# A change to a kernel

A Trainium2 kernel in Tile. Each change is traced through the code before it is run; then its result is given, and at the end why.

## The inputs

From the reference program:

~~~python
D_MODEL = 1024
BATCH = 1
SEQ = 256
DEPTH = 2
GRID_W = 64
CTX_LEN = 256
N_MIXERS = 3
N_CONV_LAYERS = (DEPTH + 2) // N_MIXERS
N_RET_LAYERS = (DEPTH + 1) // N_MIXERS
N_ATT_LAYERS = DEPTH // N_MIXERS
CONV_WIDTH = 31
RET_HEADS = 4
RET_QK_DIM = D_MODEL // RET_HEADS
RET_V_DIM = 2 * D_MODEL // RET_HEADS
RET_CHUNK = 128
ATT_Q_HEADS = 16
ATT_KV_HEADS = 4
ATT_HEAD_DIM = 64
ATT_WINDOW = 128
ATT_BLOCK = 128
FFN_HIDDEN = -(-8 * D_MODEL // (3 * 256)) * 256
ROPE_BASE = 10000.0
NORM_EPS = 1e-6
NEG_INF = -1e30
kernel_name = 'hybrid_conv_retention_swa_dit'
_drawn_inputs = setup_inputs
def setup_inputs(seed: int = 0) -> dict:
    key = jax.random.key(seed)
    ks = iter(jax.random.split(key, 32))
    nrm = lambda shape, scale: jax.random.normal(next(ks), shape, jnp.float32) * scale
    D = D_MODEL
    ret_proj = 2 * RET_HEADS * RET_QK_DIM + 2 * RET_HEADS * RET_V_DIM
    att_proj = (ATT_Q_HEADS + 2 * ATT_KV_HEADS) * ATT_HEAD_DIM
    gam = 1.0 - np.exp(np.linspace(np.log(1.0 / 32), np.log(1.0 / 512), RET_HEADS))
    dec_logit = jnp.asarray(np.log(gam / (1.0 - gam)), jnp.float32)
    return {
        'x': nrm((BATCH, SEQ, D), 1.0),
        'c': nrm((BATCH, D), 1.0),
        'ctx': nrm((BATCH, CTX_LEN, D), 1.0),
        'c_ctx': nrm((D,), 1.0),
        'ada_w': nrm((DEPTH, D, 6 * D), 0.5 * D ** -0.5),
        'ada_b': nrm((DEPTH, 6 * D), 0.01),
        'norm_mix': 1.0 + nrm((DEPTH, D), 0.02),
        'norm_ffn': 1.0 + nrm((DEPTH, D), 0.02),
        'conv_w1': nrm((N_CONV_LAYERS, D, 2 * D), D ** -0.5),
        'conv_b1': nrm((N_CONV_LAYERS, 2 * D), 0.01),
        'conv_dw': nrm((N_CONV_LAYERS, CONV_WIDTH, D), CONV_WIDTH ** -0.5),
        'conv_dw_b': nrm((N_CONV_LAYERS, D), 0.01),
        'conv_norm': 1.0 + nrm((N_CONV_LAYERS, D), 0.02),
        'conv_w2': nrm((N_CONV_LAYERS, D, D), D ** -0.5),
        'ret_w_in': nrm((N_RET_LAYERS, D, ret_proj), D ** -0.5),
        'ret_decay_f': dec_logit[None] + nrm((N_RET_LAYERS, RET_HEADS), 0.1),
        'ret_decay_b': dec_logit[None] + nrm((N_RET_LAYERS, RET_HEADS), 0.1),
        'ret_w_out': nrm((N_RET_LAYERS, RET_HEADS * RET_V_DIM, D), (RET_HEADS * RET_V_DIM) ** -0.5),
        'att_w_qkv': nrm((N_ATT_LAYERS, D, att_proj), D ** -0.5),
        'att_q_norm': 1.0 + nrm((N_ATT_LAYERS, ATT_HEAD_DIM), 0.02),
        'att_k_norm': 1.0 + nrm((N_ATT_LAYERS, ATT_HEAD_DIM), 0.02),
        'att_sink': nrm((N_ATT_LAYERS, ATT_Q_HEADS), 0.5),
        'att_w_o': nrm((N_ATT_LAYERS, ATT_Q_HEADS * ATT_HEAD_DIM, D), (ATT_Q_HEADS * ATT_HEAD_DIM) ** -0.5),
        'ffn_w_gu': nrm((DEPTH, D, 2 * FFN_HIDDEN), D ** -0.5),
        'ffn_w_down': nrm((DEPTH, FFN_HIDDEN, D), FFN_HIDDEN ** -0.5),
    }
def setup_inputs(seed=0):
    import zlib
    import numpy as np
    out = dict(_drawn_inputs(seed))
    spreads = {}
    factors = {'ada_b': 3.517,
     'norm_mix': 6.812,
     'norm_ffn': 6.538,
     'conv_b1': 8.0,
     'conv_dw_b': 8.0,
     'conv_norm': 8.0}
    for name, (base, spread) in spreads.items():
        noise = np.random.default_rng([zlib.crc32(name.encode()), seed]).standard_normal(out[name].shape)
        drawn = base * np.exp(spread * noise) if base else spread * noise
        out[name] = jnp.asarray(drawn.astype(out[name].dtype))
    for name, factor in factors.items():
        out[name] = (out[name] * factor).astype(out[name].dtype)
    return out
~~~

## The kernel

This version passes the check below.

~~~python
from contextlib import ExitStack
import numpy as np
import concourse.bass as bass
from concourse import mybir
from concourse._compat import with_exitstack
F32 = mybir.dt.float32
F32R = mybir.dt.float32r
I32 = mybir.dt.int32
AF = mybir.ActivationFunctionType
ALU = mybir.AluOpType
PSUM = bass.MemoryType.PSUM
P = 128
D = 1024
KC = D // P
TOK = 256
TAPS = 31
PAD = TAPS // 2
HID = 2816
HC = HID // P
HEADS = 4
DK = 256
DV = 512
EPS = 1e-6
CST_W = 292
_SM = {}
_o = 0
for _n, _w in (("cT", 256), ("ab", 96), ("ng", 32), ("b1", 16), ("dw", KC * TAPS), ("dwb", 8),
               ("cn", 8), ("dec", 8)):
    _SM[_n] = (_o, _o + _w)
    _o += _w
SMALL_W = _o
ADA_PAIRS = [(f, 8 + f) for f in range(8)]
ADA_PAIRS += [(16 + 2 * i, 17 + 2 * i) for i in range(4)]
ADA_PAIRS += [(24 + f, 32 + f) for f in range(8)]
K_PAIRS = 2
GROUPS = [0, 3, 3, 3, 3, 3, 5, 5]
POOL = [7, 7, 7, 7, 7, 7, 6, 5]
MAXG = 5
LATE = (5, 6, 7)
GLU_DVE = (7,)
FIRST = 18
CUT = 7
LO_DVE = (2, 3, 4, 5, 6, 7)
MEAN_AT = 4
Z4 = 1
WSPLIT = 4
K4 = 5
YW = TOK + 2 * PAD
FILL = [0, 0, 0, 0, 0, 0, 2, 2]
T2 = 5
@with_exitstack
def trunk_kernel(ctx: ExitStack, tc, x_in, ctx_in, cond, small, consts, rope, dist, ada, adat,
                 w1a, w1b, dwd, w2, gu0, dn0, dn0l, wqk, wv, wg, wo, gu1, dn1, out):
    nc = tc.nc
    cp = ctx.enter_context(tc.tile_pool(name="cp", bufs=1))
    wp = ctx.enter_context(tc.tile_pool(name="wp", bufs=3))
    pA = ctx.enter_context(tc.tile_pool(name="pA", bufs=1))
    sp = ctx.enter_context(tc.tile_pool(name="sp", bufs=2))
    ps = ctx.enter_context(tc.tile_pool(name="ps", bufs=1, space=PSUM))
    pss = ExitStack()
    psa = pss.enter_context(tc.tile_pool(name="psa", bufs=1, space=PSUM))
    acc_pool = [psa, 4]
    def acc(name):
        return acc_pool[0].tile([P, 512], F32, tag="acc", name=name, bufs=acc_pool[1])
    def aux(name):
        return ps.tile([P, 512], F32, tag="aux", name=name, bufs=2)
    one = cp.tile([P, 1], F32, name="one")
    nc.gpsimd.memset(one, 1.0)
    tabl = cp.tile([P, 1], F32, name="tabl")
    nc.scalar.activation(tabl, one, AF.Silu)
    sm = cp.tile([P, SMALL_W], F32, name="sm")
    nc.scalar.dma_start(sm, small)
    cst = cp.tile([P, CST_W], F32, name="cst")
    nc.scalar.dma_start(cst, consts)
    ident = cst[:, 0:128]
    sel = cst[:, 128:130]
    neg_mean0 = cst[:, 130:258]
    mean32 = cst[:, 258:290]
    sel2 = cst[:, 290:292]
    def smc(n):
        a, b = _SM[n]
        return sm[:, a:b]
    res = cp.tile([P, 4, D], F32, name="res")
    def load_tokens(src, t0):
        for t in range(2):
            nc.sync.dma_start(res[:, t0 + t, :], src[t * P:(t + 1) * P, :])
    load_tokens(x_in, 0)
    mods = [cp.tile([P, 48, 2], F32, name=f"mods{l}") for l in range(2)]
    modA = [[cp.tile([P, KC, 2], F32, name=f"modA{l}{j}") for j in range(2)] for l in range(2)]
    ab = smc("ab").rearrange("p (l c) -> p l c", l=2)
    ng = smc("ng").rearrange("p (l c) -> p l c", l=4)
    csil = cp.tile([P, KC, 32], F32, name="csil")
    nc.scalar.activation(csil.rearrange("p k c -> p (k c)"), smc("cT"), AF.Silu)
    pin = tc.keep_in_program_order
    def load(src, n=2048, name="w", also=lambda i: None):
        raw = wp.tile([P, 2048], F32, tag="raw", name="raw_" + name)
        also(nc.sync.dma_start(raw[:, :n], src))
        return raw
    def split_hi(raw, n, name, also=lambda i: None):
        out_ = []
        for c in range(0, n, 1024):
            m = min(1024, n - c)
            hi = wp.tile([P, 1024], F32R, tag="wh", name="wh_" + name, bufs=WSPLIT)
            lo = wp.tile([P, 1024], F32R, tag="wl", name="wl_" + name, bufs=WSPLIT)
            also(nc.scalar.activation(hi[:, :m], raw[:, c:c + m], AF.Copy))
            out_.append((hi, lo))
        return out_
    def split_lo(raw, n, parts, eng=None, also=lambda i: None):
        for i, (hi, lo) in enumerate(parts):
            c = 1024 * i
            m = min(1024, n - c)
            also((eng or nc.vector).tensor_tensor(lo[:, :m], raw[:, c:c + m], hi[:, :m].bitcast(F32), op=ALU.subtract))
    def weights(src, n=2048, name="w", also=lambda i: None):
        raw = load(src, n, name)
        parts = split_hi(raw, n, name, also)
        split_lo(raw, n, parts, None, also)
        return parts
    def kview(ws, width):
        per_ = 1024 // width
        def at(k, c=slice(0, None)):
            w = ws[k // per_]
            o = (k % per_) * width
            stop = width if c.stop is None else c.stop
            return w[0][:, o + c.start:o + stop], w[1][:, o + c.start:o + stop]
        return at
    def mm3(o, a, b, first, last, also=lambda i: None):
        also(nc.tensor.matmul(o, a[0], b[0], start=first, stop=False))
        also(nc.tensor.matmul(o, a[0], b[1], start=False, stop=False))
        also(nc.tensor.matmul(o, a[1], b[0], start=False, stop=last))
    def rsqrt(a, y, shape):
        i1 = sp.tile(shape, I32, tag="rs_i", name="rs_i")
        nh = sp.tile(shape, F32, tag="rs_h", name="rs_h")
        tt = sp.tile(shape, F32, tag="rs_t", name="rs_t")
        nc.vector.tensor_scalar(i1, a.bitcast(I32), 1, None, op0=ALU.arith_shift_right)
        nc.vector.tensor_scalar(y.bitcast(I32), i1, -1.0, 1597463007.0, op0=ALU.mult, op1=ALU.add)
        nc.vector.tensor_scalar(nh, a, -0.5, None, op0=ALU.mult)
        for _ in range(3):
            nc.vector.tensor_tensor(tt, y, y, op=ALU.mult)
            nc.vector.tensor_tensor(tt, tt, nh, op=ALU.mult)
            nc.vector.scalar_tensor_tensor(y, tt, 1.5, y, op0=ALU.add, op1=ALU.mult)
    ada_k4 = [False]
    def ada_load(i):
        if ada_k4[0] and i % 2:
            raw = [sp.tile([P, 1024], F32, tag="k4", name=f"raw_ada{i}", bufs=K4) for _ in range(2)]
            for hf in range(2):
                nc.sync.dma_start(raw[hf], ada[i, :, 1024 * hf:1024 * hf + 1024])
        else:
            r = load(ada[i], name=f"ada{i}")
            raw = [r[:, 0:1024], r[:, 1024:2048]]
        return [r.rearrange("p (k c) -> p k c", c=256) for r in raw]
    def ada_block(i, raw=None):
        raw = ada_load(i) if raw is None else raw
        pa = aux(f"ada{i}")
        for k in range(KC):
            j = k % 4
            nc.tensor.matmul(pa[32 * j:32 * j + 32, 0:256], csil[:, k, :], raw[k // 4][:, j, :],
                             start=(k < 4), stop=(k >= 4))
        sb = sp.tile([P, 256], F32, tag="adasb", name="adasb")
        nc.scalar.activation(sb, pa[:, 0:256], AF.Copy)
        for h in range(2):
            nc.tensor.matmul(pa[:, 256 + 2 * h:258 + 2 * h], sb[:, 128 * h:128 * h + 128], sel,
                             start=True, stop=True)
        for h in range(2):
            c = ADA_PAIRS[i][h]
            nc.scalar.activation(mods[0][:, c, :], pa[:, 256 + 2 * h:258 + 2 * h], AF.Identity,
                                 bias=ab[:, 0, c:c + 1])
    def mod_scale(l, j, f0=0, f1=KC):
        c = 8 if j == 0 else 32
        g = ng[:, 2 * l + j, f0:f1].unsqueeze(2).to_broadcast([P, f1 - f0, 2])
        nc.vector.scalar_tensor_tensor(modA[l][j][:, f0:f1, :], mods[l][:, c + f0:c + f1, :], 1.0, g,
                                       op0=ALU.add, op1=ALU.mult)
    def mod_AB(l, j, f, s):
        c = (0 if j == 0 else 24) + f
        return modA[l][j][:, f, s:s + 1], mods[l][:, c, s:s + 1]
    dr = ctx.enter_context(tc.tile_pool(name="dr", bufs=1, space=bass.MemoryType.DRAM))
    gate_rows = {}
    def gate_to_rows(l, j):
        c = 16 if j == 0 else 40
        pt = aux(f"gr{l}{j}")
        cs = sp.tile([P, 2, KC], F32, tag="gcs", name="gcs")
        nc.scalar.activation(cs, mods[l][:, c:c + KC, :].rearrange("p c s -> p s c"), AF.Copy)
        nc.tensor.transpose(pt[0:16, 0:P], cs.rearrange("p s c -> p (s c)"), ident)
        sb = sp.tile([16, P], F32, tag="grow", name="grow")
        nc.scalar.activation(sb, pt[0:16, 0:P], AF.Copy)
        d = dr.tile([2, D], F32, name=f"grd{l}{j}")
        nc.sync.dma_start(d.rearrange("s (c p) -> (s c) p", p=P), sb)
        gate_rows[l, j] = d
    def gate_bc(l, j, s):
        g = sp.tile([P, D], F32, tag="k4", name=f"gate{l}{j}{s}", bufs=K4)
        nc.sync.dma_start(g, gate_rows[l, j][s:s + 1, :].to_broadcast([P, D]))
        return g
    def normed(tiles, xt=None):
        n = len(tiles)
        outs = [xt[:, i, :] if xt is not None else sp.tile([P, D], F32, tag="k4", name="xn", bufs=K4)
                for i in range(n)]
        ss = sp.tile([P, n], F32, tag="ss", name="ss")
        for i, t in enumerate(tiles):
            nc.scalar.activation(outs[i], res[:, t, :], AF.Square, accum_out=ss[:, i:i + 1])
        a = sp.tile([P, n], F32, tag="rs_a", name="rs_a")
        rstd = sp.tile([P, n], F32, tag="rstd", name="rstd")
        nc.vector.tensor_scalar(a, ss, 1.0 / D, EPS, op0=ALU.mult, op1=ALU.add)
        rsqrt(a, rstd, [P, n])
        for i, t in enumerate(tiles):
            nc.vector.tensor_scalar(outs[i], res[:, t, :], rstd[:, i:i + 1], None, op0=ALU.mult)
        return outs
    def new_act(pool, name):
        return (pool.tile([P, KC, 512], F32R, tag="ah", name="ah_" + name),
                pool.tile([P, KC, 512], F32R, tag="al", name="al_" + name))
    def t2(name):
        return sp.tile([P, 512], F32, tag="t2", name=name, bufs=T2)
    def split_to(hi, lo, t):
        nc.vector.tensor_copy(hi, t)
        nc.vector.tensor_tensor(lo, t, hi.bitcast(F32), op=ALU.subtract)
    def norm(l, j, s, tiles, h, c0):
        xs = normed(tiles)
        w = P * len(tiles)
        fb = 512 // w
        for f0 in range(0, KC, fb):
            pt = aux(f"tr{l}{j}{s}").rearrange("p (f t) -> p f t", f=fb)
            for fi in range(fb):
                for i, xn in enumerate(xs):
                    nc.tensor.transpose(pt[:, fi, P * i:P * i + P], xn[:, P * (f0 + fi):P * (f0 + fi + 1)], ident)
            t = t2("tmod").rearrange("p (f t) -> p f t", f=fb)
            for fi in range(fb):
                A, B = mod_AB(l, j, f0 + fi, s)
                nc.scalar.activation(t[:, fi, :], pt[:, fi, :], AF.Identity, scale=A, bias=B)
            split_to(h[0][:, f0:f0 + fb, c0:c0 + w], h[1][:, f0:f0 + fb, c0:c0 + w], t)
    def residual(t, n, pacc, gate):
        tmp = t2("rtmp")
        sl = slice(512 * n, 512 * n + 512)
        nc.vector.tensor_tensor(tmp, pacc, gate[:, sl], op=ALU.mult)
        nc.vector.tensor_tensor(res[:, t, sl], res[:, t, sl], tmp, op=ALU.add)
    cvs = ExitStack()
    cv = cvs.enter_context(tc.tile_pool(name="cv", bufs=1))
    h = new_act(pA, "h0")
    load_tokens(ctx_in, 2)
    ada0 = ada_load(0)
    xn4 = cv.tile([P, 4, D], F32, tag="big", name="xn4")
    xs = normed([0, 1], xn4[:, 0:2, :]) + normed([2, 3], xn4[:, 2:4, :])
    b1 = smc("b1")
    dw = smc("dw").rearrange("p (c t) -> p c t", c=KC)
    dwb = smc("dwb")
    cn = smc("cn")
    pa0 = [(acc(f"a{p}"), acc(f"g{p}")) for p in range(K_PAIRS)]
    for f in range(KC):
        ada_block(f, ada0 if f == 0 else None)
        mod_scale(0, 0, f, f + 1)
        pt = aux("tr_start")
        for i in range(4):
            nc.tensor.transpose(pt[:, P * i:P * i + P], xs[i][:, P * f:P * f + P], ident)
        t = t2("tmod")
        for s in range(2):
            A, B = mod_AB(0, 0, f, s)
            nc.scalar.activation(t[:, TOK * s:TOK * s + TOK], pt[:, TOK * s:TOK * s + TOK], AF.Identity,
                                 scale=A, bias=B)
        split_to(h[0][:, f, :], h[1][:, f, :], t)
        wh, wl = weights(w1a[f], n=256 * K_PAIRS, name=f"w1a{f}")[0]
        for p in range(K_PAIRS):
            for g in range(2):
                c = slice(256 * p + 128 * g, 256 * p + 128 * g + 128)
                mm3(pa0[p][g], (wh[:, c], wl[:, c]), (h[0][:, f, :], h[1][:, f, :]), f == 0, f == KC - 1)
    yc = cv.tile([P, KC, 512], F32, tag="big", name="yc")
    def glu_gate(ch, pg):
        sg = cv.tile([P, 512], F32, tag="sg", name="sg", bufs=1)
        pin(nc.scalar.activation(sg, pg, AF.Sigmoid, bias=b1[:, KC + ch:KC + ch + 1]))
        return sg.rearrange("p (s t) -> p s t", s=2)
    def glu(ch, pa, sg):
        y = cv.tile([P, 2, YW], F32, tag="y", name="y", bufs=4)
        nc.gpsimd.memset(y[:, :, 0:PAD], 0.0)
        nc.gpsimd.memset(y[:, :, PAD + TOK:], 0.0)
        yv = y[:, :, PAD:PAD + TOK]
        av = pa.rearrange("p (s t) -> p s t", s=2)
        if ch in GLU_DVE:
            pin(nc.vector.scalar_tensor_tensor(yv, av, b1[:, ch:ch + 1], sg, op0=ALU.add, op1=ALU.mult))
        else:
            pin(nc.scalar.activation(yv, av, AF.Identity, bias=b1[:, ch:ch + 1]))
            pin(nc.gpsimd.tensor_tensor(yv, yv, sg, op=ALU.mult))
        return y
    def shifted(ch, y):
        yd = dr.tile([4, 32, 2 * YW], F32, name=f"yd{ch}")
        nc.sync.dma_start(yd.rearrange("q c t -> (q c) t"), y.rearrange("p s t -> p (s t)"))
        n = GROUPS[ch]
        dg = cv.tile([P, MAXG, 4, 32], F32, tag="dg", name="dg", bufs=2)
        nc.sync.dma_start(dg[:, :n], dwd[:, ch, :n])
        z4 = cv.tile([P, 4, 2 * YW], F32, tag="z4", name="z4", bufs=Z4)
        w = 2 * YW - 3
        for s in range(4):
            nc.sync.dma_start(z4[32 * s:32 * s + 32, :, 0:w], yd[:, :, s:s + w].rearrange("q c t -> c q t"))
        return z4, dg
    def dwconv_pe(ch, zd):
        cb = psa.tile([P, 512], F32, tag="cv", name=f"cv{ch}", bufs=2)
        n = GROUPS[ch]
        for g in range(n):
            z4, dg = zd
            for q in range(4):
                m = z4[:, q, :].rearrange("p (s t) -> p s t", s=2)[:, :, 4 * g:4 * g + TOK]
                pin(nc.tensor.matmul(cb[32 * q:32 * q + 32, :], dg[:, g, q, :], m,
                                     start=(g == 0), stop=(g == n - 1)))
        return cb
    def tap(ch, y, j):
        return y[:, :, j:j + TOK], dw[:, ch, j:j + 1]
    def dwconv_pool(ch, y, negm0):
        pacc = cv.tile([P, 2, TOK], F32, tag="pacc", name="pacc", bufs=3)
        a, w = tap(ch, y, TAPS - 1)
        pin(nc.scalar.activation(pacc, a, AF.Identity, scale=w, bias=dwb[:, ch:ch + 1]))
        for j in range(TAPS - POOL[ch], TAPS - 1):
            a, w = tap(ch, y, j)
            pr = cv.tile([P, 2, TOK], F32, tag="pr", name="pr", bufs=3)
            pin(nc.scalar.activation(pr, a, AF.Copy, scale=w))
            pin(nc.gpsimd.tensor_tensor(pacc, pacc, pr, op=ALU.add))
        if negm0 is not None:
            pin(nc.gpsimd.tensor_tensor(pacc, pacc, negm0.rearrange("p (s t) -> p s t", s=2), op=ALU.add))
        return pacc
    def dwconv_dve(ch, y, pacc, cb, j0=0, j1=TAPS):
        late = ch in LATE
        dst = lacc[ch] if late else cb
        cacc = dst.rearrange("p (s t) -> p s t", s=2)
        b = 4 * GROUPS[ch]
        e = TAPS - POOL[ch]
        for j in range(max(b, j0), min(e, j1)):
            a, w = tap(ch, y, j)
            if j == b and (late or b == 0):
                pin(nc.vector.tensor_scalar(cacc, a, w, None, op0=ALU.mult))
            else:
                pin(nc.vector.scalar_tensor_tensor(cacc, a, w, cacc, op0=ALU.mult, op1=ALU.add))
        if j1 >= e:
            o = yc[:, ch, :].rearrange("p (s t) -> p s t", s=2)
            pin(nc.vector.tensor_tensor(o, pacc, cacc, op=ALU.add))
            if late:
                pin(nc.vector.tensor_tensor(o, o, cb.rearrange("p (s t) -> p s t", s=2), op=ALU.add))
    ada_k4[0] = True
    todo = list(range(8, 20))
    def fill(n):
        for _ in range(min(n, len(todo))):
            ada_block(todo.pop(0))
    pst = aux("stats")
    sqs = {}
    def square(ch):
        sqs[ch] = cv.tile([P, 512], F32, tag="sq", name="sq", bufs=4)
        pin(nc.scalar.activation(sqs[ch], yc[:, ch, :], AF.Square))
    def stats(ch):
        for i, src in enumerate((yc[:, ch, :], sqs.pop(ch))):
            q = 2 * (ch % 2) + i
            pin(nc.tensor.matmul(pst[32 * q:32 * q + 32, :], mean32, src, start=(ch < 2), stop=(ch >= KC - 2)))
    ys, zs4, cbs = {}, {}, {}
    def pair_half(ch, g, dst, w):
        c = slice(128 * g, 128 * g + 128)
        for k in range(KC):
            mm3(dst, w(k, c), (h[0][:, k, :], h[1][:, k, :]), k == 0, k == KC - 1, pin)
    def provisional_mean():
        pm = aux("mean0")
        pin(nc.tensor.matmul(pm, neg_mean0, yc[:, 0, :], start=True, stop=True))
        negm0 = cv.tile([P, 512], F32, name="negm0")
        pin(nc.scalar.activation(negm0, pm, AF.Copy))
        return negm0
    def centre(c):
        pin(nc.gpsimd.tensor_tensor(yc[:, c, :], yc[:, c, :], negm0, op=ALU.add))
    w2w = [None, None]
    def load_w2(n, eng=None, also=lambda i: None):
        raws = [load(w2[n, i], name=f"w2_{n}{i}") for i in range(2)]
        parts = [split_hi(raws[i], 2048, f"w2_{n}{i}", also) for i in range(2)]
        for i in range(2):
            split_lo(raws[i], 2048, parts[i], eng, also)
        w2w[n] = kview(parts[0] + parts[1], 512)
    w1w = {}
    def w1_hi(ch):
        raw = load(w1b[ch - K_PAIRS], name=f"w1b{ch}")
        w1w[ch] = (raw, split_hi(raw, 2048, f"w1b{ch}", pin))
    def w1_lo(ch):
        raw, parts = w1w[ch]
        split_lo(raw, 2048, parts, nc.vector if ch in LO_DVE else nc.gpsimd, pin)
        w1w[ch] = kview(parts, 256)
    paccs = {}
    negm0 = None
    lacc = {}
    sgs = [glu_gate(p, pa0[p][1]) if p == 0 else None for p in range(K_PAIRS)]
    for step in range(KC + 2):
        c = step - 2
        if step < KC:
            if step < K_PAIRS:
                pa, pg = pa0[step]
                sg = sgs[step] or glu_gate(step, pg)
            else:
                pa, pg = acc(f"a{step}"), acc(f"g{step}")
                pair_half(step, 1, pg, w1w[step])
                sg = glu_gate(step, pg)
        if c >= 0:
            cbs[c] = dwconv_pe(c, zs4.pop(c))
            if step > KC:
                stats(4)
                stats(5)
        if K_PAIRS <= step < KC:
            pair_half(step, 0, pa, w1w.pop(step))
        if step == MEAN_AT:
            negm0 = provisional_mean()
        if MEAN_AT + 1 < step < KC:
            stats(2 * (step - MEAN_AT - 2))
            stats(2 * (step - MEAN_AT - 2) + 1)
        if step == KC - 1:
            cut = 4 * GROUPS[c] + CUT
            lacc[c] = acc(f"lacc{c}")
            dwconv_dve(c, ys[c], None, cbs[c], 0, cut)
        if step < KC:
            ys[step] = glu(step, pa, sg)
            zs4[step] = shifted(step, ys[step]) if GROUPS[step] else None
            if step == KC - 1:
                pin(nc.scalar.activation(tabl, one, AF.Silu))
        if c in LATE and c not in lacc:
            lacc[c] = acc(f"lacc{c}")
        nxt = step + 2 if K_PAIRS <= step + 2 < KC else None
        if nxt:
            w1_hi(nxt)
        if 0 <= step - 1 < KC:
            paccs[step - 1] = dwconv_pool(step - 1, ys[step - 1], negm0)
        if c == 0:
            dwconv_dve(c, ys[c], paccs[c], cbs[c], 0, FIRST)
            w1_lo(nxt)
            dwconv_dve(c, ys.pop(c), paccs.pop(c), cbs.pop(c), FIRST)
        elif c > 0:
            dwconv_dve(c, ys.pop(c), paccs.pop(c), cbs.pop(c), cut if step == KC - 1 else 0)
        if c and nxt:
            w1_lo(nxt)
        if step == MEAN_AT + 1:
            for i in range(MEAN_AT - 1):
                centre(i)
        if MEAN_AT < step < KC:
            i = 2 * (step - MEAN_AT - 1)
            square(i)
            if step < KC - 1:
                square(i + 1)
        if step >= KC:
            if step > KC:
                load_w2(0, nc.gpsimd, pin)
            square(step - 3)
            if step > KC:
                square(KC - 1)
        if c >= 0:
            fill(FILL[c])
    for i in range(6, KC):
        stats(i)
    gate_to_rows(0, 0)
    srow = t2("srow")
    nc.scalar.activation(srow, pst, AF.Copy)
    ptk = aux("stats_t")
    for t in range(4):
        nc.tensor.matmul(ptk[:, 2 * t:2 * t + 2], srow[:, P * t:P * t + P], sel2, start=True, stop=True)
    pmd = aux("mean_bc")
    for q in range(4):
        nc.tensor.matmul(pmd[32 * q:32 * q + 32, :], sel2[:, 0:1].to_broadcast([P, 32]), srow, start=True, stop=True)
    mb = cv.tile([P, 512], F32, tag="sq", name="mb", bufs=4)
    nc.scalar.activation(mb, pmd, AF.Copy)
    for ch in range(KC):
        nc.gpsimd.tensor_tensor(yc[:, ch, :], yc[:, ch, :], mb, op=ALU.subtract)
    st = cv.tile([P, 4, 2], F32, name="st")
    nc.vector.tensor_copy(st.rearrange("p t i -> p (t i)"), ptk[:, 0:8])
    md, vv = st[:, :, 0], st[:, :, 1]
    def token_row(cols, name):
        pb = aux(name)
        for t in range(4):
            for q in range(4):
                nc.tensor.matmul(pb[32 * q:32 * q + 32, P * t:P * t + P], cols[:, t:t + 1].to_broadcast([P, 32]), ident,
                                 start=True, stop=True)
        return pb
    mq = cv.tile([P, 4], F32, name="mq")
    va = cv.tile([P, 4], F32, name="va")
    rn = cv.tile([P, 4], F32, name="rn")
    nc.vector.tensor_tensor(mq, md, md, op=ALU.mult)
    nc.vector.scalar_tensor_tensor(va, vv, EPS, mq, op0=ALU.add, op1=ALU.subtract)
    rsqrt(va, rn, [P, 4])
    prs = token_row(rn, "rstd_bc")
    z = new_act(pA, "z")
    for ch in range(KC):
        zt = t2("zt")
        nc.vector.tensor_tensor(zt, yc[:, ch, :], prs, op=ALU.mult)
        zs = t2("zs")
        nc.scalar.activation(zs, zt, AF.Silu, scale=cn[:, ch:ch + 1])
        split_to(z[0][:, ch, :], z[1][:, ch, :], zs)
    ada_k4[0] = False
    cvs.close()
    pss.close()
    acc_pool[:] = [ctx.enter_context(tc.tile_pool(name="psb", bufs=1, space=PSUM)), 6]
    pB = ctx.enter_context(tc.tile_pool(name="pB", bufs=1))
    fill(len(todo))
    mod_scale(0, 1)
    gates = [gate_bc(0, 0, 0), gate_bc(0, 0, 1)]
    ads = ExitStack()
    ad = ads.enter_context(tc.tile_pool(name="ad", bufs=1))
    crow = ad.tile([P, 2, D], F32, name="crow")
    nc.scalar.dma_start(crow.rearrange("p s k -> p (s k)"), cond[0:1, :].to_broadcast([P, 2 * D]))
    nc.scalar.activation(crow, crow, AF.Silu)
    nc.gpsimd.memset(mods[1], 0.0)
    junk = ad.tile([P, D], F32, name="junk")
    def ada_rows(i):
        l, c0 = (0, 40 + 2 * i) if i < 4 else (1, 2 * (i - 4))
        raw = load(adat[i], name=f"adat{i}").rearrange("p (c k) -> p c k", c=2)
        both = l == 0 or c0 < 2 * KC
        for c in range(2):
            for s in range(2 if both else 1):
                nc.vector.scalar_tensor_tensor(junk, raw[:, c, :], 1.0, crow[:, s, :], op0=ALU.mult, op1=ALU.mult,
                                               accum_out=mods[l][:, c0 + c, s:s + 1])
        for s in range(2 if both else 1):
            m = mods[l][:, c0:c0 + 2, s]
            nc.vector.tensor_tensor(m, m, ab[:, l, c0:c0 + 2], op=ALU.add)
    adr = list(range(28))
    def fill_rows(n):
        for _ in range(min(n, len(adr))):
            ada_rows(adr.pop(0))
    for n in range(2):
        pw = [acc(f"w2_{n}{t}") for t in range(4)]
        if n:
            load_w2(n)
        w = w2w[n]
        order = ([(t, k) for k in range(KC) for t in range(4)] if n == 0
                 else [(t, k) for t in range(4) for k in range(KC)])
        for t, k in order:
            tk = slice(P * t, P * t + P)
            mm3(pw[t], (z[0][:, k, tk], z[1][:, k, tk]), w(k), k == 0, k == KC - 1)
            if k == KC - 1:
                residual(t, n, pw[t], gates[t // 2])
    h = new_act(pB, "h0f")
    norm(0, 1, 0, [0, 1], h, 0)
    norm(0, 1, 1, [2, 3], h, TOK)
    gates = None
    groups = [(0, 8), (8, 8), (16, 6)]
    for gi, (j0, gn) in enumerate(groups):
        hid = new_act(pA, f"hid{gi}")
        for j in range(j0, j0 + gn):
            w = kview(weights(gu0[j], name=f"gu0_{j}"), 256)
            pa, pb = acc(f"fa{j}"), acc(f"fb{j}")
            halves = [(0, 256), (256, 512)] if j < 2 else [(0, 512)]
            for c0, c1 in halves:
                for g, dst in enumerate((pa, pb)):
                    c = slice(128 * g, 128 * g + 128)
                    for k in range(KC):
                        mm3(dst[:, c0:c1], w(k, c), (h[0][:, k, c0:c1], h[1][:, k, c0:c1]),
                            k == 0, k == KC - 1)
            sa = t2("sa")
            nc.scalar.activation(sa, pa, AF.Silu)
            t = t2("hidt")
            nc.vector.tensor_tensor(t, sa, pb, op=ALU.mult)
            split_to(hid[0][:, j - j0, :], hid[1][:, j - j0, :], t)
            fill_rows(-(-len(adr) // max(1, 20 - j)))
        if gates is None:
            gate_to_rows(0, 1)
            gates = [gate_bc(0, 1, 0), gate_bc(0, 1, 1)]
        last = gi == len(groups) - 1
        if not last:
            for n in range(2):
                pw = [acc(f"dn{gi}{n}{t}") for t in range(4)]
                for kh in range(2):
                    w = kview(weights(dn0[4 * gi + 2 * n + kh], name=f"dn0_{gi}{n}{kh}"), 512)
                    for t in range(4):
                        tk = slice(P * t, P * t + P)
                        for k in range(4):
                            kk = 4 * kh + k
                            mm3(pw[t], (hid[0][:, kk, tk], hid[1][:, kk, tk]), w(k), kk == 0, kk == gn - 1)
                for t in range(4):
                    residual(t, n, pw[t], gates[t // 2])
        else:
            for n in range(2):
                pw = [acc(f"dnl{n}{t}") for t in range(4)]
                w = kview(sum((weights(dn0l[n, i], n=1024, name=f"dn0_l{n}{i}") for i in range(3)), []), 512)
                order = ([(t, k) for k in range(gn) for t in range(4)] if n == 0
                         else [(t, k) for t in range(4) for k in range(gn)])
                for t, k in order:
                    tk = slice(P * t, P * t + P)
                    mm3(pw[t], (hid[0][:, k, tk], hid[1][:, k, tk]), w(k), k == 0, k == gn - 1)
                    if k == gn - 1:
                        residual(t, n, pw[t], gates[t // 2])
    assert not adr
    ads.close()
    mod_scale(1, 0)
    h = new_act(pB, "h1")
    norm(1, 0, 0, [0, 1], h, 0)
    norm(1, 0, 1, [2, 3], h, TOK)
    mod_scale(1, 1)
    gate_to_rows(1, 0)
    gate_to_rows(1, 1)
    rp = res[:, 2:4, :].rearrange("p a (b c) -> p a b c", b=2)
    nc.scalar.dma_start(rp, rope)
    rt = ctx.enter_context(tc.tile_pool(name="rt", bufs=1))
    Wd = pA.tile([P, HEADS, 4, TOK], F32, tag="al", name="Wd")
    dec = smc("dec")
    lg = rt.tile([P, 8], F32, name="lg")
    def decay_tables():
        dt = rt.tile([P, 4, 512], F32, tag="vh", name="dist")
        nc.scalar.dma_start(dt, dist)
        t8 = [rt.tile([P, 8], F32, name=f"t8_{i}") for i in range(4)]
        nc.vector.tensor_scalar(t8[0], dec, 0.0, None, op0=ALU.min)
        nc.vector.scalar_tensor_tensor(t8[1], t8[0], 2.0, dec, op0=ALU.mult, op1=ALU.subtract)
        nc.scalar.activation(t8[1], t8[1], AF.Exp)
        nc.vector.tensor_scalar(t8[2], t8[1], 2.0, None, op0=ALU.add)
        nc.vector.reciprocal(t8[2], t8[2])
        nc.vector.tensor_tensor(t8[1], t8[1], t8[2], op=ALU.mult)
        nc.vector.tensor_tensor(t8[2], t8[1], t8[1], op=ALU.mult)
        nc.vector.tensor_scalar(t8[3], t8[2], 1.0 / 19, 1.0 / 17, op0=ALU.mult, op1=ALU.add)
        for q in range(15, 0, -2):
            nc.vector.tensor_tensor(t8[3], t8[3], t8[2], op=ALU.mult)
            nc.vector.tensor_scalar(t8[3], t8[3], 1.0 / q, None, op0=ALU.add)
        nc.vector.tensor_tensor(t8[3], t8[3], t8[1], op=ALU.mult)
        nc.vector.scalar_tensor_tensor(lg, t8[3], -2.0, t8[0], op0=ALU.mult, op1=ALU.add)
        for hd in range(HEADS):
            f, b = lg[:, hd:hd + 1], lg[:, 4 + hd:5 + hd]
            wx = Wd[:, hd, 0:2, :].rearrange("p m c -> p (m c)")
            wc = Wd[:, hd, 2:4, :].rearrange("p m c -> p (m c)")
            e = t2("e")
            nc.vector.tensor_scalar(e, dt[:, 0, :], f, None, op0=ALU.mult)
            nc.vector.scalar_tensor_tensor(e, dt[:, 1, :], b, e, op0=ALU.mult, op1=ALU.add)
            nc.scalar.activation(wx, e, AF.Exp)
            for m in range(2):
                dg = Wd[:, hd, m, P * m:P * m + P]
                nc.vector.tensor_tensor(dg, dg, ident, op=ALU.add)
            nc.scalar.activation(wc, dt[:, 2, :], AF.Exp, scale=f)
            e = t2("e")
            nc.scalar.activation(e, dt[:, 3, :], AF.Exp, scale=b)
            nc.vector.tensor_tensor(wc, wc, e, op=ALU.add)
    decay_tables()
    def hs(k, t):
        tk = slice(P * t, P * t + P)
        return (h[0][:, k, tk], h[1][:, k, tk])
    def proj(src, name, dsts):
        for kh in range(2):
            w = kview(weights(src[kh], name=f"{name}{kh}"), 512)
            for t, dst, c in dsts:
                for k in range(4):
                    kk = 4 * kh + k
                    mm3(dst, hs(kk, t), w(k, c), kk == 0, kk == KC - 1)
    oT = None
    gate = None
    for hd in range(HEADS):
        pq = [acc(f"qk{hd}{t}") for t in range(2)]
        pk = [acc(f"kc{hd}{t}") for t in range(2)]
        allc, kc_ = slice(0, 512), slice(256, 512)
        proj(wqk[hd], f"qk{hd}", [(0, pq[0], allc), (1, pq[1], allc), (2, pk[0][:, 0:256], kc_), (3, pk[1][:, 0:256], kc_)])
        qn = sp.tile([P, 2, 512], F32, tag="k4", name="qn", bufs=K4)
        kn = t2("kn").rearrange("p (t c) -> p t c", t=2)
        for t in range(2):
            u = t2("ru")
            v5 = pq[t].rearrange("p (b r i) -> p b r i", b=4, r=2)
            u5 = u.rearrange("p (b r i) -> p b r i", b=4, r=2)
            s5 = rp[:, t, 1, :].rearrange("p (b r i) -> p b r i", b=4, r=2)
            for r in range(2):
                nc.vector.tensor_tensor(u5[:, :, r, :], v5[:, :, 1 - r, :], s5[:, :, r, :], op=ALU.mult)
            nc.vector.tensor_tensor(qn[:, t, :], pq[t], rp[:, t, 0, :], op=ALU.mult)
            nc.gpsimd.tensor_tensor(qn[:, t, :], qn[:, t, :], u, op=ALU.add)
        for t in range(2):
            nc.scalar.activation(kn[:, t, :], pk[t][:, 0:256], AF.Copy, scale=DK ** -0.5)
        pv_ = [acc(f"v{hd}{t}") for t in range(4)]
        proj(wv[hd], f"v{hd}", [(t, pv_[t], allc) for t in range(4)])
        vh_ = rt.tile([P, 4, DV], F32R, tag="vh", name="vh")
        vl_ = rt.tile([P, 4, DV], F32R, tag="vl", name="vl")
        for t in range(4):
            nc.scalar.activation(vh_[:, t, :], pv_[t], AF.Copy)
            nc.vector.tensor_tensor(vl_[:, t, :], pv_[t], vh_[:, t, :].bitcast(F32), op=ALU.subtract)
        qT = [rt.tile([P, 2, TOK], F32R, tag=f"qT{i}", name="qT") for i in range(2)]
        kT = [rt.tile([P, 2, 2, TOK], F32R, tag=f"kT{i}", name="kT") for i in range(2)]
        for which in range(3):
            pt = aux(f"qkT{hd}{which}").rearrange("p (d t) -> p d t", d=2)
            for t in range(2):
                for d in range(2):
                    src = kn[:, t, P * d:P * d + P] if which == 2 else \
                        qn[:, t, 256 * which + P * d:256 * which + P * d + P]
                    nc.tensor.transpose(pt[:, d, P * t:P * t + P], src, ident)
            dst = qT if which == 0 else [a[:, which - 1, :, :] for a in kT]
            nc.scalar.activation(dst[0], pt, AF.Copy)
            nc.vector.tensor_tensor(dst[1], pt, dst[0].bitcast(F32), op=ALU.subtract)
        Ph = sp.tile([P, 4, TOK], F32R, tag="k4", name="Ph", bufs=K4)
        Pl = sp.tile([P, 4, TOK], F32R, tag="k4", name="Pl", bufs=K4)
        for s in range(2):
            psc = aux(f"sc{hd}{s}").rearrange("p (m c) -> p m c", m=2)
            for m in range(2):
                mk = slice(P * m, P * m + P)
                for d in range(2):
                    mm3(psc[:, m, :], (kT[0][:, s, d, mk], kT[1][:, s, d, mk]), (qT[0][:, d, :], qT[1][:, d, :]),
                        d == 0, d == 1)
            pt_ = t2("pdec").rearrange("p (m c) -> p m c", m=2)
            nc.vector.tensor_tensor(pt_, psc, Wd[:, hd, 2 * s:2 * s + 2, :], op=ALU.mult)
            split_to(Ph[:, 2 * s:2 * s + 2, :], Pl[:, 2 * s:2 * s + 2, :], pt_)
        pg_ = [acc(f"g{hd}{t}") for t in range(2)]
        proj(wg[hd], f"g{hd}", [(t, pg_[t], allc) for t in range(2)])
        sg_ = sp.tile([P, 2, DV], F32, tag="k4", name="sgt", bufs=K4)
        for t in range(2):
            nc.scalar.activation(sg_[:, t, :], pg_[t], AF.Silu)
        if hd % 2 == 0:
            o4 = pA.tile([P, KC, 512], F32R, tag="ah", name="oT").rearrange("p k (b t) -> p b k t", b=2)
            oT = [o4[:, 0], o4[:, 1]]
        po = [acc(f"o{hd}{t}") for t in range(2)]
        ss = sp.tile([P, 2], F32, tag="ss", name="ss")
        for t in range(2):
            tk = slice(P * t, P * t + P)
            for m in range(4):
                mm3(po[t], (Ph[:, m, tk], Pl[:, m, tk]), (vh_[:, m, :], vl_[:, m, :]), m == 0, m == 3)
            nc.scalar.activation(t2("junk"), po[t], AF.Square, accum_out=ss[:, t:t + 1])
        a2 = sp.tile([P, 2], F32, tag="rs_a", name="rs_a")
        rstd = sp.tile([P, 2], F32, tag="rstd", name="rstd")
        nc.vector.tensor_scalar(a2, ss, 1.0 / DV, EPS, op0=ALU.mult, op1=ALU.add)
        rsqrt(a2, rstd, [P, 2])
        ro = sg_
        for t in range(2):
            nc.vector.scalar_tensor_tensor(ro[:, t, :], po[t], rstd[:, t:t + 1], sg_[:, t, :],
                                           op0=ALU.mult, op1=ALU.mult)
        for c2 in range(2):
            pt = aux(f"oT{hd}{c2}").rearrange("p (d t) -> p d t", d=2)
            for d in range(2):
                for t in range(2):
                    c = P * (2 * c2 + d)
                    nc.tensor.transpose(pt[:, d, P * t:P * t + P], ro[:, t, c:c + P], ident)
            k0 = 4 * (hd % 2) + 2 * c2
            nc.scalar.activation(oT[0][:, k0:k0 + 2, :], pt, AF.Copy)
            nc.vector.tensor_tensor(oT[1][:, k0:k0 + 2, :], pt, oT[0][:, k0:k0 + 2, :].bitcast(F32), op=ALU.subtract)
        if hd % 2 == 1:
            if gate is None:
                gate = gate_bc(1, 0, 0)
            for n in range(2):
                pw = [acc(f"wo{hd}{n}{t}") for t in range(2)]
                w = kview(weights(wo[hd // 2, n, 0], name=f"wo{hd}{n}0") +
                          weights(wo[hd // 2, n, 1], name=f"wo{hd}{n}1"), 512)
                for t in range(2):
                    tk = slice(P * t, P * t + P)
                    for k in range(8):
                        mm3(pw[t], (oT[0][:, k, tk], oT[1][:, k, tk]), w(k), k == 0, k == 7)
                    residual(t, n, pw[t], gate)
    h = new_act(pB, "h1f")
    for t in range(2):
        norm(1, 1, 0, [t], h, P * t)
    gate = gate_bc(1, 1, 0)
    py = [[acc(f"y{t}{n}") for n in range(2)] for t in range(2)]
    NB = HC // 2
    hids = {}
    def up(j):
        h4 = rt.tile([P, 2, 2, TOK], F32R, tag=f"kT{j % 2}", name="hidT")
        hid = [h4[:, 0], h4[:, 1]]
        w = kview(weights(gu1[j, 0], name=f"gu1_{j}0") + weights(gu1[j, 1], name=f"gu1_{j}1"), 512)
        pt = aux(f"hT{j}").rearrange("p (d t) -> p d t", d=2)
        for t in range(2):
            pu = acc(f"u{j}{t}")
            for kk in range(KC):
                mm3(pu, hs(kk, t), w(kk), kk == 0, kk == KC - 1)
            sa = t2("sa1")[:, 0:256]
            nc.scalar.activation(sa, pu[:, 0:256], AF.Silu)
            hn = t2("hn")[:, 0:256]
            nc.vector.tensor_tensor(hn, sa, pu[:, 256:512], op=ALU.mult)
            for d in range(2):
                nc.tensor.transpose(pt[:, d, P * t:P * t + P], hn[:, P * d:P * d + P], ident)
        nc.scalar.activation(hid[0], pt, AF.Copy)
        nc.vector.tensor_tensor(hid[1], pt, hid[0].bitcast(F32), op=ALU.subtract)
        hids[j] = hid
    def down(j):
        hid = hids.pop(j)
        w = kview(weights(dn1[j], name=f"dn1_{j}"), 1024)
        for t in range(2):
            tk = slice(P * t, P * t + P)
            for n in range(2):
                c = slice(512 * n, 512 * n + 512)
                for k in range(2):
                    mm3(py[t][n], (hid[0][:, k, tk], hid[1][:, k, tk]), w(k, c),
                        j == 0 and k == 0, j == NB - 1 and k == 1)
    for j in range(NB):
        up(j)
        if j:
            down(j - 1)
    down(NB - 1)
    for t in range(2):
        for n in range(2):
            residual(t, n, py[t][n], gate)
            nc.sync.dma_start(out[P * t:P * t + P, 512 * n:512 * n + 512], res[:, t, 512 * n:512 * n + 512])
_OUTS = [((TOK, D), "float32")]
def _blk(w, kc, cols):
    return np.ascontiguousarray(w.reshape(kc, P, cols).transpose(1, 0, 2)).reshape(P, kc * cols)
def _chunks_t(v):
    a = v.reshape(v.shape[:-1] + (v.shape[-1] // P, P))
    return np.moveaxis(a, -1, 0)
def _shape_constants():
    cst = np.zeros((P, CST_W), np.float32)
    cst[:, 0:128] = np.eye(P, dtype=np.float32)
    for j in range(4):
        for c in range(2):
            cst[32 * j + c, 128 + c] = 1.0
    cst[:, 130:258] = -1.0 / P
    cst[:, 258] = 1.0 / D
    for j in range(4):
        cst[32 * j, 290 + j % 2] = 1.0
    t = np.arange(TOK)
    rows = (t // 64).astype(np.float32)
    cols = (t % 64).astype(np.float32)
    inv = (np.float32(10000.0) ** (-np.arange(64, dtype=np.float32) / np.float32(64))).astype(np.float32)
    ar = (rows[:, None] * inv).astype(np.float64)
    ac = (cols[:, None] * inv).astype(np.float64)
    CC = np.concatenate([np.cos(ar), np.cos(ar), np.cos(ac), np.cos(ac)], 1)
    SS = np.concatenate([-np.sin(ar), np.sin(ar), -np.sin(ac), np.sin(ac)], 1)
    sc = DK ** -0.5
    tab = np.stack([np.concatenate([CC, CC * sc], 1), np.concatenate([SS, SS * sc], 1)], 0)
    rope = np.ascontiguousarray(tab.reshape(2, 2, P, 512).transpose(2, 1, 0, 3)).astype(np.float32)
    m = np.arange(TOK)[:, None].astype(np.float32)
    c = np.arange(TOK)[None, :].astype(np.float32)
    ds = np.stack([np.maximum(c - m, 0), np.maximum(m - c, 0), c + TOK - m, TOK - c + m], 0)
    dist = np.ascontiguousarray(ds.reshape(4, 2, P, TOK).transpose(2, 0, 1, 3)).reshape(P, 4, 512)
    return cst, rope, dist.astype(np.float32)
def kernel(**inputs):
    import concourse.bacc as _bacc
    import concourse.tile as _tile
    from concourse.bass_utils import run_bass_kernel_spmd as _run
    i = {k: np.asarray(v) for k, v in inputs.items()}
    f32 = np.float32
    cT = np.zeros((P, KC, 32), f32)
    cT[:, :, 0] = i["c"].reshape(KC, P).T
    cT[:, :, 1] = i["c_ctx"].reshape(KC, P).T
    small = np.zeros((P, SMALL_W), f32)
    def put(n, a):
        s, e = _SM[n]
        small[:, s:e] = a.reshape(P, e - s)
    put("cT", cT)
    put("ab", _chunks_t(i["ada_b"]))
    ng = np.stack([i["norm_mix"][0], i["norm_ffn"][0], i["norm_mix"][1], i["norm_ffn"][1]], 0)
    put("ng", _chunks_t(ng))
    put("b1", _chunks_t(i["conv_b1"][0]))
    put("dw", np.ascontiguousarray(_chunks_t(i["conv_dw"][0]).transpose(0, 2, 1)))
    put("dwb", _chunks_t(i["conv_dw_b"][0]))
    put("cn", _chunks_t(i["conv_norm"][0]))
    put("dec", np.broadcast_to(np.concatenate([i["ret_decay_f"][0], i["ret_decay_b"][0]])[None, :], (P, 8)))
    aw = i["ada_w"][0].reshape(KC, P, 48, P)
    order = np.array(ADA_PAIRS).reshape(-1)
    ada = np.ascontiguousarray(aw[:, :, order, :].reshape(KC, P, 20, 256).transpose(2, 1, 0, 3))
    ada = ada.reshape(20, P, 2048)
    at = np.concatenate([i["ada_w"][0][:, 40 * P:], i["ada_w"][1]], 1)
    adat = np.ascontiguousarray(at.reshape(D, 28, 2, P).transpose(1, 3, 2, 0)).reshape(28, P, 2048)
    cond = np.concatenate([i["c"].reshape(-1), i["c_ctx"].reshape(-1)])[None, :]
    w1 = i["conv_w1"][0].reshape(KC, P, 2, KC, P)
    w1a = np.ascontiguousarray(w1[:, :, :, :K_PAIRS].transpose(0, 1, 3, 2, 4)).reshape(KC, P, 256 * K_PAIRS)
    w1b = np.ascontiguousarray(w1[:, :, :, K_PAIRS:].transpose(3, 1, 0, 2, 4)).reshape(KC - K_PAIRS, P, 2048)
    dwd = np.zeros((4, 32, KC, MAXG, 4, 32), f32)
    dwt = i["conv_dw"][0][:4 * MAXG].reshape(MAXG, 4, KC, 4, 32)
    for c in range(32):
        dwd[:, c, :, :, :, c] = dwt[:, :, :, :, c].transpose(1, 2, 0, 3)
    dwd = dwd.reshape(P, KC, MAXG, 4, 32)
    def nblk(w, kb, n):
        K, N = w.shape
        a = w.reshape(K // (P * kb), kb, P, N // n, n).transpose(3, 0, 2, 1, 4)
        return np.ascontiguousarray(a).reshape(N // n, K // (P * kb), P, kb * n)
    w2 = nblk(i["conv_w2"][0], 4, 512)
    gu = i["ffn_w_gu"]
    g0 = gu[0].reshape(KC, P, 2, HC, P).transpose(3, 1, 0, 2, 4)
    gu0 = np.ascontiguousarray(g0).reshape(HC, P, 2048)
    dn = i["ffn_w_down"]
    parts = [nblk(dn[0][1024 * g:1024 * g + 1024], 4, 512).reshape(4, P, 2048) for g in range(2)]
    dn0 = np.concatenate(parts, 0)
    dn0l = nblk(dn[0][2048:2816], 2, 512)
    wi = i["ret_w_in"][0]
    q = wi[:, 0:1024].reshape(D, HEADS, 1, 256)
    k = wi[:, 1024:2048].reshape(D, HEADS, 1, 256)
    wqk = nblk(np.concatenate([q, k], 2).reshape(D, 2048), 4, 512)
    wv = nblk(wi[:, 2048:4096], 4, 512)
    wg = nblk(wi[:, 4096:6144], 4, 512)
    wo = np.stack([nblk(i["ret_w_out"][0][1024 * a:1024 * a + 1024], 4, 512) for a in range(2)], 0)
    g1 = gu[1].reshape(D, 2, HC // 2, 256).transpose(0, 2, 1, 3).reshape(D, 2 * HID)
    gu1 = nblk(g1, 4, 512)
    dn1 = nblk(dn[1], 2, 1024).reshape(HC // 2, P, 2048)
    cst, rope, dist = _shape_constants()
    vals = dict(x=i["x"][0], ctx=i["ctx"][0], cond=cond, small=small, consts=cst, rope=rope, dist=dist, ada=ada, adat=adat,
                w1a=w1a, w1b=w1b, dwd=dwd, w2=w2, gu0=gu0, dn0=dn0, dn0l=dn0l, wqk=wqk, wv=wv, wg=wg, wo=wo, gu1=gu1, dn1=dn1)
    nc = _bacc.Bacc("TRN2", target_bir_lowering=False, num_devices=1)
    arrays, args = {}, []
    for name, a in vals.items():
        a = np.ascontiguousarray(a)
        arrays[f"in_{name}_dram"] = a
        args.append(nc.dram_tensor(f"in_{name}_dram", a.shape, mybir.dt.from_np(a.dtype), kind="ExternalInput").ap())
    for j, (shape, dtype) in enumerate(_OUTS):
        dt = mybir.dt.from_np(np.dtype(dtype))
        args.append(nc.dram_tensor(f"out_{j}_dram", shape, dt, kind="ExternalOutput").ap())
    with _tile.TileContext(nc, schedule_with_timeline_sim=True) as tc:
        trunk_kernel(tc, *args)
    r = _run(nc, [arrays], core_ids=[0])
    return r.results[0]["out_0_dram"].reshape(1, TOK, D)
~~~

## The check

Each version is built for the chip and then run in the instruction-level simulator with its race detector on. The run must end, and the outputs must be finite and agree with the reference within bounds. A version can fail by a data race, a semaphore race, a deadlock, NaN or inf, wrong values, a read of memory that it has not written, or a refusal by the build. The simulator fills memory that was never written with NaN and refuses most reads of bytes that still belong to an earlier tile. Tile gives a tile its slot at its first write; tiles of one tag take their slots in the order in which the code first writes them, while other ready work may be reordered; a deadlock over slots is found when the kernel is built.

## Change 1, to the kernel above

~~~diff
--- before.py
+++ after.py
@@ -42,11 +42,11 @@
 CUT = 7
 LO_DVE = (2, 3, 4, 5, 6, 7)
 MEAN_AT = 4
-Z4 = 1
+Z4 = 2
 WSPLIT = 4
 K4 = 5
 YW = TOK + 2 * PAD
-FILL = [0, 0, 0, 0, 0, 0, 2, 2]
+FILL = [0, 0, 0, 0, 0, 0, 3, 0]
 T2 = 5
 @with_exitstack
 def trunk_kernel(ctx: ExitStack, tc, x_in, ctx_in, cond, small, consts, rope, dist, ada, adat,
@@ -305,7 +305,7 @@
         pin(nc.scalar.activation(pacc, a, AF.Identity, scale=w, bias=dwb[:, ch:ch + 1]))
         for j in range(TAPS - POOL[ch], TAPS - 1):
             a, w = tap(ch, y, j)
-            pr = cv.tile([P, 2, TOK], F32, tag="pr", name="pr", bufs=3)
+            pr = cv.tile([P, 2, TOK], F32, tag="pr", name="pr", bufs=2)
             pin(nc.scalar.activation(pr, a, AF.Copy, scale=w))
             pin(nc.gpsimd.tensor_tensor(pacc, pacc, pr, op=ALU.add))
         if negm0 is not None:
@@ -336,7 +336,7 @@
     pst = aux("stats")
     sqs = {}
     def square(ch):
-        sqs[ch] = cv.tile([P, 512], F32, tag="sq", name="sq", bufs=4)
+        sqs[ch] = cv.tile([P, 512], F32, tag="sq", name="sq", bufs=2)
         pin(nc.scalar.activation(sqs[ch], yc[:, ch, :], AF.Square))
     def stats(ch):
         for i, src in enumerate((yc[:, ch, :], sqs.pop(ch))):
@@ -350,7 +350,7 @@
     def provisional_mean():
         pm = aux("mean0")
         pin(nc.tensor.matmul(pm, neg_mean0, yc[:, 0, :], start=True, stop=True))
-        negm0 = cv.tile([P, 512], F32, name="negm0")
+        negm0 = t2("negm0")
         pin(nc.scalar.activation(negm0, pm, AF.Copy))
         return negm0
     def centre(c):
@@ -438,7 +438,6 @@
             fill(FILL[c])
     for i in range(6, KC):
         stats(i)
-    gate_to_rows(0, 0)
     srow = t2("srow")
     nc.scalar.activation(srow, pst, AF.Copy)
     ptk = aux("stats_t")
@@ -447,7 +446,7 @@
     pmd = aux("mean_bc")
     for q in range(4):
         nc.tensor.matmul(pmd[32 * q:32 * q + 32, :], sel2[:, 0:1].to_broadcast([P, 32]), srow, start=True, stop=True)
-    mb = cv.tile([P, 512], F32, tag="sq", name="mb", bufs=4)
+    mb = cv.tile([P, 512], F32, tag="sq", name="mb", bufs=2)
     nc.scalar.activation(mb, pmd, AF.Copy)
     for ch in range(KC):
         nc.gpsimd.tensor_tensor(yc[:, ch, :], yc[:, ch, :], mb, op=ALU.subtract)
@@ -457,9 +456,8 @@
     def token_row(cols, name):
         pb = aux(name)
         for t in range(4):
-            for q in range(4):
-                nc.tensor.matmul(pb[32 * q:32 * q + 32, P * t:P * t + P], cols[:, t:t + 1].to_broadcast([P, 32]), ident,
-                                 start=True, stop=True)
+            nc.tensor.matmul(pb[:, P * t:P * t + P], cols[:, t:t + 1].to_broadcast([P, P]), ident,
+                             start=True, stop=True)
         return pb
     mq = cv.tile([P, 4], F32, name="mq")
     va = cv.tile([P, 4], F32, name="va")
@@ -480,6 +478,8 @@
     pss.close()
     acc_pool[:] = [ctx.enter_context(tc.tile_pool(name="psb", bufs=1, space=PSUM)), 6]
     pB = ctx.enter_context(tc.tile_pool(name="pB", bufs=1))
+    fill(todo.index(12) if 12 in todo else 0)
+    gate_to_rows(0, 0)
     fill(len(todo))
     mod_scale(0, 1)
     gates = [gate_bc(0, 0, 0), gate_bc(0, 0, 1)]
@@ -496,11 +496,11 @@
         both = l == 0 or c0 < 2 * KC
         for c in range(2):
             for s in range(2 if both else 1):
-                nc.vector.scalar_tensor_tensor(junk, raw[:, c, :], 1.0, crow[:, s, :], op0=ALU.mult, op1=ALU.mult,
-                                               accum_out=mods[l][:, c0 + c, s:s + 1])
+                pin(nc.vector.scalar_tensor_tensor(junk, raw[:, c, :], 1.0, crow[:, s, :], op0=ALU.mult, op1=ALU.mult,
+                                                   accum_out=mods[l][:, c0 + c, s:s + 1]))
         for s in range(2 if both else 1):
             m = mods[l][:, c0:c0 + 2, s]
-            nc.vector.tensor_tensor(m, m, ab[:, l, c0:c0 + 2], op=ALU.add)
+            pin(nc.vector.tensor_tensor(m, m, ab[:, l, c0:c0 + 2], op=ALU.add))
     adr = list(range(28))
     def fill_rows(n):
         for _ in range(min(n, len(adr))):
~~~

### Trace

**Step 1. The diff, hunk by hunk.**
- `Z4 = 2`: tag `z4` in pool `cv` gets a second slot.
- `FILL` becomes `[..., 3, 0]`: three `ada_block` calls at c=6, none at c=7.
- `pr` goes from 3 slots to 2.
- `sq` goes from 4 slots to 2, for squares and for `mb`.
- `negm0` leaves `cv` for the rotating tag `t2` (`T2 = 5`).
- `gate_to_rows(0, 0)` moves from before `srow` to after the pool closes, behind `fill(todo.index(12) if 12 in todo else 0)`.
- `token_row` writes 128 partitions with one matmul per t instead of four of 32.
- The DVE instructions of `ada_rows` become pinned.

**Step 2. Does SBUF still hold the conv phase?** One z4 slot is 4·572·4 = 9152 bytes. Removed: one pr (2048), two sq (4096), negm0 (2048), together 8192. Net growth is 960 bytes, so the total is added up, with each tile rounded to 32 bytes.
- `cp`: 32 + 32 + 2688 (sm, 672 columns) + 1184 (cst) + 16384 (res) + 768 + 256 + 1024 = 22368.
- `wp`: 3·8192 + 4·4096 + 4·4096 = 57344.
- `pA`: 32768.
- `sp`: k4 20480, t2 10240, adasb 2048, grow 1024, gcs 128, six small tags of 64 = 384; sum 34304.
- `cv`, new: big 16384, sg 2048, y 4·2304 = 9216, dg 5120, z4 18304, pacc 6144, pr 4096, sq 4096, four small 128; sum 65536.

The total is 212320. The Trainium skill's SBUF page gives about 208 KiB usable on trn2, which is about 212,800 bytes. That leaves about 500 bytes. It fits, narrowly; the later phases replace `cv` with `pB`, `ad` and `rt`, whose sizes are unchanged.

**Step 3. z4 with two slots.** The DMA writes columns 0:569 of 572. The furthest read is s=1, g=4: 286 + 16 + 256 = 558, below 569, so no unwritten byte is read. `shifted(step)` writes at step and `dwconv_pe` reads at step+2; channel 0 has no groups and gets `None`. An additional slot only relaxes the order.

**Step 4. Can two `sq` slots deadlock or lose a square?** Running the loop:
- Step 5: `square(0)`, `square(1)` fill both slots.
- Step 6: `stats(0)`, `stats(1)` come earlier in the code, on PE; then `square(2)`, `square(3)`.
- Step 7: `stats(2)`, `stats(3)`, then only `square(4)`, because `step < KC - 1` is false.
- Step 8: no stats; `square(step - 3)` = `square(5)` takes the slot of 3, already read at step 7.
- Step 9: `stats(4)`, `stats(5)` after `dwconv_pe(7)`; then `square(6)`, `square(7)`.
- After the loop: `stats(6)`, `stats(7)`, then `mb`, whose data chain (pmd, srow, pst) already lies behind `stats(7)`.

At most two are live, and every release precedes the claiming write in program order. The pinned ACT queue therefore waits only on PE work that is earlier in the code.

**Step 5. pr with two slots.** ACT writes `pr`, Pool adds it into `pacc`, both pinned in the same order. The ACT write of product j waits for Pool's add of product j−2, and Pool needs nothing from ACT beyond product j−2 for that. No cycle; only overlap is lost.

**Step 6. Is negm0 overwritten while still read?** `provisional_mean` at step 4 claims a t2 slot after the eight `tmod` tiles. Its readers are the three `centre` calls at step 5 and `dwconv_pool` for channels 3 to 7, the last at step 8. The next t2 claims are `srow`, then `zt`/`zs`; nothing in the loop takes t2, `ada_block` included. With five slots, `srow` and the first three z tiles take the other four; the one that reuses negm0's slot waits for the release, which depends on readers earlier in the code. The shape [P, 512] and F32 are as before, so the `rearrange` still holds.

**Step 7. FILL and the raw and aux slots.** At step 8, blocks 8, 9, 10 run: 8 and 10 on `raw`, 9 on two `k4` tiles. Step 9 then loads two w2 raws. Three raw slots hold ada8, ada10 and w2_00, once the w1b raws have been split; w2_01 needs ada8 released, which needs its matmuls, which need an aux bank. `pst` holds one aux bank from `stats(0)` at step 6; `mean0` is done, so the other serves 8, 9, 10 in turn. None of those waits for w2. Afterwards `ptk` takes that bank, and `pmd` the next one free: `srow` releases `pst`. `prs` follows once `ptk` is copied to `st` or `pmd` to `mb`. This chain closes too.

**Step 8. Are the gate columns written before the moved reader?** `gate_to_rows(0, 0)` reads `mods[0]` columns 16 to 23, which are `ADA_PAIRS` 8 to 11. The loop completes 8, 9, 10, leaving todo = [11, 12, ..., 19]; `todo.index(12)` is 1, so `fill(1)` runs block 11 before the transpose. `ada_k4[0]` is already False, so block 11 takes `raw`, which `ada_load` handles in its else branch. `gate_bc(0, 0, s)` follows later, so `gate_rows[0, 0]` exists, and its DRAM tile is tracked. The pools used (`sp`, `ps`, `dr`) are still open; only `cv` and `psa` have closed.

**Step 9. token_row.** The stationary operand is `cols[:, t:t + 1].to_broadcast([P, P])`, 128×128 fp32 with column step 0; the moving operand is `ident`, 128 columns. out[m, n] = Σk cols[k]·ident[k, n] = cols[n] on all 128 partitions, the value the four 32-partition pieces gave. Four outputs of 128 columns fill 512 fp32, one bank. Each is a single matmul with `start=True`; the Trainium skill's PSUM page says such a matmul clears bits, not data, so the earlier columns stay readable. The readers, `zt` for eight channels, take prs [P, 512] fully written.

**Step 10. Pins in ada_rows.** The pinned DVE chain runs i = 0 to 27 in code order. Each waits for its raw load, `crow`, the `mods[1]` memset and ab, all earlier in the code; raw slots are also claimed in code order against the gu0 and dn0 loads. Program order therefore satisfies every edge. `accum_out` with `pin` is a combination not printed elsewhere; what `keep_in_program_order` does with it is not printed, though it takes the returned instruction as with other DVE calls. The in-place bias add stays behind its accumulations on the same tiles.

**Step 11. Weighing.** No fault stands. The riskiest new access is `negm0` in the rotating t2 tag, closed by the absence of any t2 claim between `provisional_mean` and `srow`; close behind comes the gate read, closed by `fill(todo.index(12) ...)`. The remaining doubt is the SBUF margin of about 500 bytes, where a small hidden builder allocation would make the build refuse. The forecast is that the version passes.

Verdict before the run: it passes the check (chance of passing: 85 in 100).

### Result

The version passed the check.

## Why change 1 passed

A near version read memory that it had not written, or went out of bounds:

~~~text
RuntimeError: Attempt to read data for sbuf tensor mods0_84 (id: 11) accessed memory that's partially uninitialized
~~~

From that version to this one:

~~~diff
--- before.py
+++ after.py
@@ -474,5 +474,4 @@
         nc.scalar.activation(zs, zt, AF.Silu, scale=cn[:, ch:ch + 1])
         split_to(z[0][:, ch, :], z[1][:, ch, :], zs)
-    gate_to_rows(0, 0)
     ada_k4[0] = False
     cvs.close()
@@ -480,4 +479,6 @@
     acc_pool[:] = [ctx.enter_context(tc.tile_pool(name="psb", bufs=1, space=PSUM)), 6]
     pB = ctx.enter_context(tc.tile_pool(name="pB", bufs=1))
+    fill(todo.index(12) if 12 in todo else 0)
+    gate_to_rows(0, 0)
     fill(len(todo))
     mod_scale(0, 1)
~~~

The riskiest place is the gate read. `gate_to_rows(0, 0)` copies `mods[l][:, c:c + KC, :]` with c = 16, so it reads columns 16 to 23. Entries 8 to 11 of `ADA_PAIRS`, (16,17), (18,19), (20,21) and (22,23), are what write them.

The earlier kernel's `FILL` ended in 2, 2, so blocks 8 to 11 were complete inside the loop, before `gate_to_rows(0, 0)`. Change 1 ends it in 3, 0: the loop finishes only blocks 8, 9 and 10 and leaves todo = [11, ..., 19].

In the passing version `fill(todo.index(12) if 12 in todo else 0)` is `fill(1)`. Block 11 writes columns 22 and 23 before the moved call reads them.

The near version differs only there: it called `gate_to_rows(0, 0)` straight after the z loop, with no fill between the step loop and the call. Its message names `mods0_84` as "partially uninitialized". The columns are not named; by the code they are most likely 22 and 23.

The rule comes from the check and the message: memory must be written before it is read. Tile orders a reader after writers that the code has already issued, so it cannot supply a write that comes later in the code.

The trace in hindsight. The forecast was right, and step 8 decided it: todo = [11, ...], index 1, block 11 written before the transpose. Step 11 ranked `negm0` as the riskiest access, with the gate read "close behind".

Step 10 is false in "Each waits for its raw load, `crow`, the `mods[1]` memset": `ada_rows` for i = 0 to 3 has l = 0 and writes `mods[0]` columns 40 to 47, so only i = 4 to 27 depend on that memset. No verdict hung on it.

The pass settles the SBUF margin of about 500 bytes (212320 of about 212,800 recounts) and the doubt about `pin` with `accum_out`, whose builder code is not printed. It says nothing about a chip.

To carry over. When a change lowers how many fill blocks run before a reader of their columns, count the blocks done by hand at the reader's new place and check that each column it reads has been written earlier in the code.
